# A change to a kernel

A Trainium2 kernel in raw Bass. Each change is traced through the code before it is run; then its result is given, and at the end why.

## The inputs

From the reference program:

~~~python
D_MODEL = 1024
BATCH = 1
SEQ = 512
DEPTH = 1
CHUNK = 64
MAX_STREAM_CHUNKS = 64
POOL_WINDOWS = (2, 4, 8, 16)
POOL_GROUPS = len(POOL_WINDOWS)
D_POOL = D_MODEL // 2
POOL_GW = D_POOL // POOL_GROUPS
D_CONV = D_MODEL // 2
CONV_WIDTH = 31
N_HEADS = 8
QK_NOPE = 64
QK_ROPE = 32
V_HEAD = 64
Q_LORA = 384
KV_LORA = 256
ROPE_THETA = 10000.0
Q_BLOCK = 128
N_BRANCH = 3
OFF_CONV = D_POOL
OFF_Q = OFF_CONV + 2 * D_CONV
OFF_KV = OFF_Q + Q_LORA
OFF_KR = OFF_KV + KV_LORA
OFF_GATE = OFF_KR + QK_ROPE
D_IN = OFF_GATE + N_BRANCH * D_MODEL
IN_SPLITS = (OFF_CONV, OFF_Q, OFF_KV, OFF_KR, OFF_GATE)
N_EXPERTS = 16
N_GROUPS = 4
EXPERTS_PER_GROUP = N_EXPERTS // N_GROUPS
TOPK_GROUPS = 1
TOP_K = 2
D_EXPERT = 512
MOE_BLOCK = 128
D_PLE = 256
DEEPNORM_ALPHA = (2 * DEPTH) ** 0.25
DEEPNORM_BETA = (8 * DEPTH) ** -0.25
LN_EPS = 1e-5
RMS_EPS = 1e-6
DEPTH_2 = 2
N_EVEN = (DEPTH_2 + 1) // 2
N_ODD = DEPTH_2 // 2
ALPHA = (2 * DEPTH_2) ** 0.25
BETA = (8 * DEPTH_2) ** -0.25
def setup_inputs(seed=0):
    out = dict(first_inputs(seed))
    for name, value in second_inputs(seed + 1).items():
        if name != "x":
            out[name + "_2"] = value
    return out
def setup_inputs(seed=0):
    import zlib
    import numpy as np
    out = dict(_drawn_inputs(seed))
    spreads = {}
    factors = {'conv_ln_b': 3.173,
     'q_norm_g': 5.097,
     'kv_norm_g': 4.255,
     'ssm_conv_b_2': 8.0,
     'ssm_d_2': 3.714,
     'ssm_norm_g_2': 8.0,
     'ffn_conv_b_2': 8.0}
    for name, (base, spread) in spreads.items():
        noise = np.random.default_rng([zlib.crc32(name.encode()), seed]).standard_normal(out[name].shape)
        drawn = base * np.exp(spread * noise) if base else spread * noise
        out[name] = jnp.asarray(drawn.astype(out[name].dtype))
    for name, factor in factors.items():
        out[name] = (out[name] * factor).astype(out[name].dtype)
    return out
~~~

## The kernel

This version passes the check below. Parts that the changes do not touch are left out, as marked.

~~~python
from contextlib import ExitStack
import numpy as np
import concourse.bass as bass
from concourse import mybir
F32 = mybir.dt.float32
I32 = mybir.dt.int32
ALU = mybir.AluOpType
ACT = mybir.ActivationFunctionType
AX = mybir.AxisListType
P = 128
S = 512
D = 1024
C8 = D // P
NT = S // P
NS = 4
SLAB = 8
# ... lines 17 to 20 left out
EXPERTS, FE, TOPK = 16, 512, 2
NEEDED = EXPERTS + (TOPK * S - EXPERTS) // P
NB = (NEEDED + 1) // 2 * 2 + 2
MORE_ROUNDS = (NB - 4) // 2
LEAST = (TOPK * S // P + 1) // 2 * 2
ALPHA1 = 2.0 ** 0.25
ALPHA2 = 4.0 ** 0.25
SSM_H, SSM_P, SSM_N = 16, 64, 128
FOX_H = 16
FF = 2816
FT = FF // P
NEG = -1e30
# ... lines 33 to 43 stand in the diff
def starts(rows, k):
    out, at = {}, 0
    for row in rows:
        out[row[0]] = at
        at += row[k]
    return out, at
SLAB0, NSLABS = starts(STAGES, 1)
T0, _ = starts(STAGES, 2)
A0, _ = starts(AUX, 1)
# ... lines 53 to 58 left out
       ("lnf1_g", 8), ("lnf1_b", 8), ("dt_bias", 1), ("a_log", 1), ("b_f", 1), ("router_bias", 16),
       ("router", 128), ("w_dt", 128), ("w_f", 128), ("pool_w", 512)]
PAR0, NPAR = starts(PAR, 1)
CST = [("ident", 128), ("ones", 128), ("mean_p", 128), ("mean_d", 128), ("mask_fox", 128), ("mask_mla", 128), ("mask_ssd", 128), ("invcnt", 64),
       ("before", 128), ("iota", NB), ("tokens", 4),
       ("invfreq", 1), ("sign", 1), ("ln_eps", 1), ("rms_eps", 1), ("zero", 1), ("one", 1), ("halfpi", 1)]
# ... lines 65 to 70 stand in the diff
           DTV=29712, DTE=30224, ACS=30736, TK=31248)
FFN = dict(G=0, PAD=11264, T=13320, SUMS=24576, E=28672)
FOX = dict(QH=0, KH=8192, V=16384, O=20480, PTS=24576, QB=25856, VB=26880, F=27392)
ARENA = 32800
class Count:
    def __init__(self, sem):
        self.sem, self.n, self.i, self.per = sem, 0, None, 0
    def inc(self, ins):
        ins.then_inc(self.sem, 1)
        self.n += 1
    def now(self, back=0):
        return self.n - back if self.i is None else self.i * self.per + (self.n - self.first * self.per - back)
    def enter(self, i, per, first=0):
        self.i, self.per, self.base, self.first = i, per, self.n, first
# ... lines 85 to 87 left out
def lin(i, per, base):
    return base if i is None else i * per + base
def one(ap):
    return ap.rearrange("p o n -> p (o n)")
def build(nc, w_stream, x, p, positions, par, cst, sel16, x_tok, slot_tok, y_slots, out):
    with ExitStack() as ctx:
        def sb(name, cols, dt=F32):
            return ctx.enter_context(nc.sbuf_tensor(name, [P, cols], dt))
        def sem(name):
            return ctx.enter_context(nc.semaphore(name))
        ring = sb("ring", NS * SLAB * P)
        Xt, Rt, SQt = sb("X", C8 * S), sb("R", C8 * S), sb("SQ", C8 * S)
        X, R, SQ = (t[:, :].rearrange("p (c s) -> p c s", s=S) for t in (Xt, Rt, SQt))
        part = sb("part", NPAR)
        cstt = sb("cstt", NCST)
        STD, RSTD = sb("STD", S), sb("RSTD", S)
        stat = sb("stat", 64)
        arena = sb("arena", ARENA)
# ... lines 106 to 111 stand in the diff
        squares_added = sem("squares_added")
        constants_loaded, x_loaded = sem("constants_loaded"), [sem(f"x_loaded{h}") for h in range(2)]
        loaded, p_loaded, sel_loaded = sem("loaded"), sem("p_loaded"), sem("sel_loaded")
        dve_step, act_step = sem("dve_step"), sem("act_step")
        ln_centred, ln_rstd, ln_scaled = sem("ln_centred"), sem("ln_rstd"), sem("ln_scaled")
        ln_squared, ln_done = sem("ln_squared"), sem("ln_done")
        r_centred, r_squared, r_sums, r_mean2, r_var, r_std, r_scaled, x_done = (
            sem(n) for n in ("r_centred", "r_squared", "r_sums", "r_mean2", "r_var", "r_std", "r_scaled", "x_done"))
        conv_in, pads_zero, pool_mixed, rope_q, k_rope, k_rope_in = (
            sem("conv_in"), sem("pads_zero"), sem("pool_mixed"), sem("rope_q"), sem("k_rope"), sem("k_rope_in"))
        att_q, att_v, att_masked, att_max, att_nm, att_rs, att_prob = (
            sem(n) for n in ("att_q", "att_v", "att_masked", "att_max", "att_nm", "att_rs", "att_prob"))
        merged, resid = sem("merged"), sem("resid")
        routed, xtok_sent, slots_known, experts_known, ints, table_zero, table_set, table_read = (
            sem(n) for n in ("routed", "xtok_sent", "slots_known", "experts_known", "ints", "table_zero", "table_set",
                             "table_read"))
        tok_sum, y_filled = sem("tok_sum"), sem("y_filled")
        xg_loaded, yo_sent = [sem(f"xg_loaded{n}") for n in range(2)], [sem(f"yo_sent{n}") for n in range(2)]
        yg_loaded = [sem(f"yg_loaded{n}") for n in range(2 * NT)]
        sc_in, sc_y, xbc_conv, xbc_done, dt_e, dt_ln, a_neg, dt_ready = (
            sem(n) for n in ("sc_in", "sc_y", "xbc_conv", "xbc_done", "dt_e", "dt_ln", "a_neg", "dt_ready"))
        ssd_dx, ssd_prev, ssd_l, ssd_e, ssd_m, ssd_d, ssd_u, dte = (
            sem(n) for n in ("ssd_dx", "ssd_prev", "ssd_l", "ssd_e", "ssd_m", "ssd_d", "ssd_u", "dte"))
        ffn_conv, ffn_g, ffn_silu = sem("ffn_conv"), sem("ffn_g"), sem("ffn_silu")
        st_prod, st_copy, st_sum, st_out, st_weights, st_inputs = (
            sem(n) for n in ("st_prod", "st_copy", "st_sum", "st_out", "st_weights", "st_inputs"))
        f_e, f_ln, f_cum, f_rows, f_ones = (sem(n) for n in ("f_e", "f_ln", "f_cum", "f_rows", "f_ones"))
        out_done = sem("out_done")
# ... lines 140 to 147 left out
        def ar(at, n, w=S, rows=slice(0, P)):
            return arena[rows, at:at + n * w].rearrange("p (c s) -> p c s", s=w)
        ident, ones, mean_p, mean_d = cm("ident"), cm("ones"), cm("mean_p"), cm("mean_d")
        _m, _o, _s, _x, _f = MIX, MOE, SSM, FOX, FFN
# ... lines 152 to 155 left out
        CQ, CKV, KT = ar(_m["CQ"], 3), ar(_m["CKV"], 2), ar(_m["KT"], 2)
# ... lines 157 to 159 left out
        XG, XST, YO = ar(_o["XG"], 2, D), ar(_o["XST"], 2 * C8, P), ar(_o["YO"], 2, D)
        SGB, ACTB, ACTT = (arena[:, _o[n]:_o[n] + S] for n in ("SGB", "ACTB", "ACTT"))
        PG, XTK, YG, MT = ar(_o["PG"], 8), ar(_o["XTK"], 4, D), ar(_o["YG"], 2 * NT, D), ar(_o["MT"], 4, D)
        PLE = ar(_o["PLE"], 2)
        SEL, AFF, CMP, RANK, KEEP, GSC, WTOK = (
            arena[:, _o["SEL"] + a:_o["SEL"] + b] for a, b in
            ((0, 128), (128, 256), (256, 512), (512, 576), (576, 640), (640, 656), (656, 720)))
        DEST, DTMP, CNT, BEND, BSTART, BCMP, BEXP = (
            arena[:, _o["SEL"] + a:_o["SEL"] + b] for a, b in
            ((720, 784), (784, 848), (848, 912), (912, 928), (928, 944), (944, 944 + 16 * NB),
             (944 + 16 * NB, 944 + 17 * NB)))
        RTMP = arena[:, _o["SEL"] + 944 + 17 * NB:_o["SEL"] + 944 + 17 * NB + MORE_ROUNDS]
        RCNT = arena[:, _o["SEL"] + 960 + 17 * NB:_o["SEL"] + 961 + 17 * NB]
        MISC = _o["SEL"] + 961 + 17 * NB
        DMM, DWT, KIN = arena[:, MISC:MISC + 8], arena[:, MISC + 8:MISC + 16], arena[:, MISC + 16:MISC + 80]
        DI, TOKI, BEI, ROUNDS, IDX, ZI = (
# ... lines 176 to 197 stand in the diff
        DTB = ar(_s["DT"], 6)
        DT, DTE, ACS, TK = (arena[:, _s[n]:_s[n] + S] for n in ("DTV", "DTE", "ACS", "TK"))
        IN1, IN2, XA = R[:, 0:2], R[:, 2:4], R[:, 4:8]
        CHP, XP = ar(_s["T"], 2, 514), ar(_s["T"] + 1028, 4, 515)
        FIRST = ar(_s["DT"], 4)
        EB, LB, MB, CSB = R[:, 0:2], R[:, 2:4], R[:, 4:6], R[:, 6:8]
        G, FP, TF = ar(_f["G"], FT), ar(_f["PAD"], 4, 514), ar(_f["T"], 4)
        H = S // 2
        SUMS = {stage: arena[:, at:at + 4096].rearrange("p (b q n) -> p b q n", b=2, q=4)
                for stage, at in (("s_in", _s["SUMS"]), ("up0", _f["SUMS"]), ("up1", _f["SUMS"]))}
        PROD = {stage: arena[:, at:at + H] for stage, at in (("s_in", _s["CB"]), ("up0", _f["E"]), ("up1", _f["E"]))}
        TS = SQt[:, :].rearrange("p (q k s) -> p q k s", q=4, k=4)
        XE = Xt[:, :].rearrange("p (k o s) -> p k o s", o=2, s=S)
        PLAIN = {"s_in": 0, "up0": 2, "up1": 2}
# ... lines 212 to 220 left out
        def st_at(kind, stage, p, n, i=None):
            per, each = dict(prod=(7, 2), copy=(3, 0), sum=(2, 0), out=(3, 2), weights=(1, 0))[kind]
            plain = PLAIN[stage]
            base = ST[stage][kind] + each * plain + per * (p - plain) + n
# ... lines 225 to 227 left out
        def pair_block(slab, q, k):
            at = ((slab + q // 2) % NS) * SLAB * P + (4 * (q % 2) + k) * P
# ... lines 230 to 244 left out
        NORMS = {}
        total = dict(centred=0, n=0, scaled=0, squared=0)
        def norm(name, c, src, dst, g, b, eps, fn=ACT.Identity, sq=SQ):
            last = {"ln2": A0["mout"]}.get(name, 0) + C8 - 1
            index = sum(m["summed"] for m in NORMS.values()) + 1
# ... lines 250 to 266 left out
        HALF = (slice(0, H), slice(H, S))
# ... lines 268 to 278 left out
        def norm_done(name, k=None):
            return NORMS[name]["scaled"] + (NORMS[name]["c"] if k is None else k + 1)
        def conv_gate_tile(m):
            return T0["branch"] + 32 + (m if m < 2 else 2 * m)
        def conv_proj_tile(m):
            return T0["branch"] + 32 + (2 + m if m < 2 else 2 * m + 1)
        block = ctx.enter_context(nc.Block())
        def m_ready(eng, t, i=None, per=0):
            eng.wait_ge(m_full, lin(i, per, t + 1))
        def a_ready(eng, t, i=None, per=0):
            eng.wait_ge(a_full, lin(i, per, t + 1))
        def m_read(eng, t, i=None, per=0):
# ... lines 291 to 296 stand in the diff
            return bank[4 + t % 4]
        @block.sync
        def _(sp):
            sp.dma_start(cstt[:, :], cst).then_inc(constants_loaded, 16)
            for h in range(2):
                sp.dma_start(X[:, 4 * h:4 * h + 4], x[h * S:(h + 1) * S].rearrange("(c p) s -> p c s", p=P))\
                    .then_inc(x_loaded[h], 16)
            sp.dma_start(part[:, :], par).then_inc(loaded, 16)
            sp.dma_start(KR.bitcast(I32), positions).then_inc(loaded, 16)
            def load(slab, row, i=None, per=0):
                if slab >= NS:
                    sp.wait_ge(slab_used, lin(i, per, slab - NS + 1))
                src = w_stream[row] if isinstance(row, int) else w_stream[bass.ds(row, 1)].rearrange("o p n -> p (o n)")
                sp.dma_start(ring[:, (slab % NS) * SLAB * P:(slab % NS + 1) * SLAB * P], src)\
                    .then_inc(slab_full[slab % NS], 16)
            def run(first, last, back):
                rounds = (last - first) // NS
                with sp.Fori(0, rounds) as i:
                    for slab in range(first, first + NS):
                        load(slab, i * NS + (slab - back), i, NS)
                for slab in range(first + rounds * NS, last):
                    load(slab, slab - back)
# ... lines 319 to 346 stand in the diff
                    sp.dma_start(out[k * P:(k + 1) * P, HALF[h]], X[:, k, HALF[h]]).then_inc(out_done, 16)
            sp.wait_ge(out_done, 2 * 16 * C8)
        @block.tensor
        def _(pe):
            st = dict(n=0, b=0, pending=False)
            def weights(width=1, i=None, per=0):
                if st["b"] == 0:
                    slab = st["n"]
                    pe.wait_ge(slab_full[slab % NS], lin(i, 16 * per // NS, 16 * (slab // NS + 1)))
                    st["pending"] = slab > 0
                at = ((st["n"] % NS) * SLAB + st["b"]) * P
                st["b"] += width
                if st["b"] == SLAB:
                    st["b"], st["n"] = 0, st["n"] + 1
                return ring[:, at:at + width * P]
            def signal(ins, final=None):
                if final is not None:
                    ins.then_inc(final, 1)
                elif st["pending"]:
                    ins.then_inc(slab_used, 1)
                    st["pending"] = False
            def tile(t, rhs, i=None, per_t=0, per_s=0, norm=None, ready=None, width=S, within=None):
                if t >= 4:
                    m_read(pe, t - 4, i, per_t)
                for k, r in enumerate(rhs):
# ... lines 372 to 376 left out
                    mm = pe.matmul(mbank(t)[:, 0:width], w, r, start=(k == 0), stop=(k == len(rhs) - 1))
# ... lines 378 to 380 left out
            def loop(rounds, tiles, slabs, body):
                n0 = st["n"]
# ... lines 383 to 386 left out
            def stats(name, waits=(), between=None):
# ... lines 388 to 391 left out
                if n["ln"]:
# ... lines 393 to 395 left out
                    for k, v in enumerate(src):
# ... lines 397 to 400 left out
                        mm = pe.matmul(abank(t)[:, :], ones, v, start=(k == 0), stop=(k == len(src) - 1))
# ... lines 402 to 408 left out
                for k in range(c):
# ... lines 410 to 413 left out
                    mm = pe.matmul(abank(t)[:, :], ones, n["sq"][:, k], start=(k == 0), stop=(k == c - 1))
# ... lines 415 to 445 left out
            def four_by_halves(t0, name, first, second):
                n0 = st["n"]
                for h in range(2):
                    for j in range(4):
                        t, slab = t0 + j, n0 + j
# ... lines 451 to 453 left out
                        for k in range(C8):
                            if j == 0:
                                pe.wait_ge(*done(name, h, k))
                            at = ((slab % NS) * SLAB + k) * P
                            mm = pe.matmul(mbank(t)[:, HALF[h]], ring[:, at:at + P], X[:, k, HALF[h]],
# ... lines 459 to 468 left out
            def attention(name):
# ... lines 470 to 481 left out
                def values(h, i=None):
# ... lines 483 to 485 left out
                    for n, blocks in enumerate((((0, 0), (1, 0), (2, 0), (3, 0)), ((1, 1), (2, 1), (3, 1)),
                                                ((2, 2), (3, 2), (3, 3)))):
                        a_read(pe, t + n - 4, i, per)
                        for m, (q, k) in enumerate(blocks):
                            tr = pe.transpose(abank(t + n)[:, m * P:(m + 1) * P],
# ... lines 491 to 494 left out
                    for k, at in enumerate((0, 512, 896, 1152)):
                        if k < 3:
                            a_read(pe, t + k, i, per)
                        mm = pe.matmul(abank(t + 3)[0:64, k * P:S], a["VB"][:, 4 * (h % 2) + k, :],
# ... lines 499 to 525 left out
            for k in range(2):
                w = weights(4)
                for t in range(NT):
                    mm = pe.matmul(mbank(T0["uv"] + t)[:, :], CKV[:, k, t * P:(t + 1) * P], w,
# ... lines 530 to 541 left out
            def branch(i):
# ... lines 543 to 559 left out
            def route(q):
# ... lines 561 to 563 left out
                for k in range(C8):
                    if q in (0, 2):
                        pe.wait_ge(*done("ln1", q // 2, k))
                    mm = pe.matmul(abank(t)[:, 16 * q:16 * q + 16], X[:, k, q * P:(q + 1) * P],
# ... lines 568 to 570 left out
            def x_by_token():
                for q in range(NT):
                    for half in range(2):
                        t = A0["xtok1"] + 2 * q + half
                        a_read(pe, t - 4)
                        for j in range(4):
                            tr = pe.transpose(abank(t)[:, j * P:(j + 1) * P], X[:, 4 * half + j, q * P:(q + 1) * P],
                                              ident)
                        tr.then_inc(a_full, 1)
# ... lines 580 to 588 left out
            for m in range(4, C8):
                tile(T0["pg"] + m, Xr)
                if m == 5:
                    t = A0["count"]
                    pe.wait_ge(routed, 1)
                    a_read(pe, t - 4)
                    for q in range(NT):
                        for r in range(q + 1):
                            pe.matmul(abank(t)[:, 16 * q:16 * q + 16], cm("before") if r == q else ones,
                                      KIN[:, 16 * r:16 * r + 16], start=(r == 0), stop=(r == q))
                    for r in range(NT):
# ... lines 600 to 642 stand in the diff
            up(0, 1)
# ... lines 644 to 660 stand in the diff
            for k in range(C8):
                t = A0["mout"] + k
                a_read(pe, t - 4)
                for q in range(NT):
                    pe.wait_ge(tok_sum, q + 1)
                    tr = pe.transpose(abank(t)[:, q * P:(q + 1) * P], MT[:, q, k * P:(k + 1) * P], ident)
                tr.then_inc(a_full, 1)
            stats("ln2", [(resid, 1)])
            t = A0["dt"]
            a_read(pe, t - 4)
            for k in range(C8):
                pe.wait_ge(ln_done, norm_done("ln2", k))
                mm = pe.matmul(abank(t)[0:16, :], pmat("w_dt", k, 16), X[:, k], start=(k == 0), stop=(k == C8 - 1))
            mm.then_inc(a_full, 1)
            def seven_products(stage, norm):
                n0, plain, t0 = st["n"], PLAIN[stage], ST[stage]["inputs"]
# ... lines 677 to 683 left out
                def eight_products():
                    for h in range(2):
                        for n in range(4):
                            slab = n0 + 2 * (n // 2)
# ... lines 688 to 692 left out
                            for k in range(C8):
# ... lines 694 to 696 left out
                                mm = pe.matmul(st_bank(stage, n)[:, HALF[h]], pair_block(slab, q, k // 2),
# ... lines 698 to 704 left out
                def pair(p, i, first=False):
                    slab = n0 + 2 * p
                    def total(q, k):
                        return SUMS[stage][:, p % 2, q, k * P:(k + 1) * P]
                    def product(out, w, v, start, used=0, normed=False, between=None):
                        for k in range(4):
# ... lines 711 to 714 left out
                            mm = pe.matmul(out, w(k), v(k), start=start and k == 0, stop=k == 3,
# ... lines 716 to 755 left out
            def sout_first(n):
# ... lines 757 to 761 left out
                for k in range(C8):
                    mm = pe.matmul(mbank(t)[:, :], weights(1), YY[:, k], start=(k == 0), stop=(n < 4 and k == C8 - 1))
                    signal(mm, m_full if n < 4 and k == C8 - 1 else None)
            def sout_more(m, g):
                t = T0["sout"] + 4 + m
                for k in range(4):
                    w = weights(1)
                    pe.wait_ge(ln_done, norm_done(f"grms{g}", k))
                    mm = pe.matmul(mbank(t)[:, :], w, YY[:, 8 + 4 * g + k], start=False, stop=(g == 1 and k == 3))
# ... lines 771 to 774 left out
            for n, src in enumerate((ACS, DT, DTE)):
                for c in range(NT):
                    tr = pe.transpose(abank(t)[:, 64 * n + 16 * c:64 * n + 16 * c + 16],
# ... lines 778 to 781 left out
            for g in range(2):
                t = A0["btok"] + g
                a_read(pe, t - 4)
                for c in range(NT):
                    tr = pe.transpose(abank(t)[:, c * P:(c + 1) * P], XBC[:, 8 + g, c * P:(c + 1) * P], ident)
                tr.then_inc(a_full, 1)
            for c in range(NT):
                for g in range(2):
                    t = A0["xtok"] + 2 * c + g
                    a_read(pe, t - 4)
                    for j in range(4):
                        tr = pe.transpose(abank(t)[:, j * P:(j + 1) * P], XBC[:, 4 * g + j, c * P:(c + 1) * P], ident)
                    tr.then_inc(a_full, 1)
            for g in range(2):
                t = A0["cb"] + g
                a_read(pe, t - 4)
                for c in range(NT):
                    cs = slice(c * P, (c + 1) * P)
                    mm = pe.matmul(abank(t)[:, cs], XBC[:, 8 + g, cs], XBC[:, 10 + g, cs], start=True, stop=True)
# ... lines 801 to 821 left out
            for j in range(C8):
# ... lines 823 to 833 left out
                for c in range(NT):
                    cs = slice(c * P, (c + 1) * P)
                    for h in (2 * j, 2 * j + 1):
                        r = slice(64 * (h % 2), 64 * (h % 2) + 64)
                        mm = pe.matmul(abank(t)[r, cs], XDT[:, c, h * 64:h * 64 + 64], MB[:, h % 2, cs],
                                       start=True, stop=(c == 0))
                    for h in (2 * j, 2 * j + 1):
                        r = slice(64 * (h % 2), 64 * (h % 2) + 64)
                        f = slice((h % 8) * 64, (h % 8) * 64 + 64)
                        if c:
                            mm = pe.matmul(abank(t)[r, cs], SQ[:, 2 * (c - 1) + h // 8, f], CSB[:, h % 2, cs],
# ... lines 845 to 889 left out
        def _(act):
# ... lines 891 to 1034 left out
            with act.Fori(0, 2) as i:
                for m in range(C8):
# ... lines 1037 to 1039 left out
                    act.activation(MSG[:, m % 2], mbank(t)[:, :], ACT.Sigmoid,
                                   bias=part[:, bass.ds(i * 8 + (PAR0["b_gate"] + m), 1)]).then_inc(m_out[t % 4], 1)
            def conv_gate(m):
                t = conv_gate_tile(m)
                m_read(act, conv_proj_tile(m - 2) if m >= 2 else T0["branch"] + 29 + 2 * m)
                m_ready(act, t)
                act.activation(MSG[:, m % 2], mbank(t)[:, :], ACT.Sigmoid, bias=pc("b_gate", 16 + m))\
                    .then_inc(m_out[t % 4], 1)
# ... lines 1048 to 1053 left out
            act.activation(AFF[:, 0:64], abank(t)[:, 0:64], ACT.Sigmoid).then_inc(a_out[t % 4], 1)
            for q in range(NT):
                for half in range(2):
                    t = A0["xtok1"] + 2 * q + half
                    a_ready(act, t)
                    act.activation(XTK[:, q, half * S:(half + 1) * S], abank(t)[:, :], ACT.Copy)\
                        .then_inc(a_out[t % 4], 1)
            for n in range(4, 8):
                a_read(act, A0["xtok1"] + n)
            act.dma_start(x_tok.rearrange("(q p) d -> p q d", p=P), XTK).then_inc(xtok_sent, 16)
            for m in range(C8):
                t = T0["pg"] + m
                m_ready(act, t)
# ... lines 1067 to 1089 stand in the diff
            silu(1)
            finish(0)
            silu(2)
            finish(1)
            silu(3)
            finish(2)
            rounds = rounds_to_run(act)
            with act.Fori(0, rounds) as i:
                silu(4, i)
# ... lines 1099 to 1108 stand in the diff
                a_ready(act, t)
                act.activation(b[0:16, 0], abank(t)[0:16, :], ACT.Identity, bias=pc(bias, 0, slice(0, 16)))\
                    .then_inc(a_out[t % 4], 1)
            def log1p_exp(b, n):
                act.wait_ge(dt_ln, 2 * n + 1)
# ... lines 1114 to 1117 left out
            def to_ends():
                act.wait_ge(dte, 1)
                for c in range(NT):
                    last = ACS[0:16, (c + 1) * P - 1:(c + 1) * P]
# ... lines 1122 to 1124 left out
            def copies(stage, p, i=None):
                a, e, b, c = (st_bank(stage, n)[:, 0:H] for n in range(4))
                act.wait_ge(st_prod, st_at("prod", stage, p, 1, i))
                act.activation(b, a, ACT.Copy).then_inc(st_copy, 1)
                act.wait_ge(st_prod, st_at("prod", stage, p, 2, i))
                act.activation(PROD[stage], e, ACT.Copy).then_inc(st_copy, 1)
                act.wait_ge(st_prod, st_at("prod", stage, p, 3, i))
                act.activation(c, b, ACT.Copy).then_inc(st_copy, 1)
# ... lines 1133 to 1266 left out
        def _(dve):
# ... lines 1268 to 1270 left out
            def norm_dve(name):
                n = NORMS[name]
                t = A0[name]
                if n["ln"]:
                    a_ready(dve, t)
                    for k in range(n["c"]):
                        ins = dve.scalar_tensor_tensor(out=n["src"][:, k], in0=abank(t)[:, :],
# ... lines 1278 to 1337 left out
            def add_up(k):
                if k:
                    sync()
                    ins = dve.tensor_tensor(SQ[:, 0], R[:, 0] if k == 1 else SQ[:, 0], R[:, k], ALU.add)
# ... lines 1342 to 1372 left out
            def residual_norm(name):
# ... lines 1374 to 1378 left out
                def shift(m):
                    if name == "lnm0" and m >= 4:
                        ins = dve.tensor_tensor(base(m), base(m), abank(t0)[:, :], ALU.subtract)
                    else:
                        ins = dve.scalar_tensor_tensor(out=base(m), in0=base(m), scalar=alpha, in1=abank(t0)[:, :],
# ... lines 1384 to 1400 left out
                def add_square(m, h):
# ... lines 1402 to 1404 left out
                    ins = dve.tensor_tensor(SUMSQ[:, cs], SUMSQ[:, cs], square_of(m)[:, cs], ALU.add)
# ... lines 1406 to 1416 left out
                def centre(h):
                    t, cs = t0 + 1 + 2 * h, HALF[h]
                    for k in range(C8):
                        ins = dve.tensor_tensor(R[:, k, cs], R[:, k, cs], abank(t)[:, 0:H], ALU.subtract)
# ... lines 1421 to 1659 left out
            for q in range(NT):
                c = slice(16 * q, 16 * q + 16)
                ins = dve.scalar_tensor_tensor(out=DEST[:, c], in0=BSTART, scalar=float(P), in1=abank(t)[:, c],
# ... lines 1663 to 1665 left out
            ins.then_inc(a_out[t % 4], 1)
            sync()
            a_read(dve, t)
            dve.tensor_scalar(BEI, BEXP, float(EXPERTS - 1), None, ALU.min).then_inc(experts_known, 1)
# ... lines 1670 to 1681 left out
                    step.inc(dve.scalar_tensor_tensor(out=CMP[:, 64 * n + 16 * q:64 * n + 16 * q + 16], in0=DEST[:, c],
                                                      scalar=DMM[:, 4 * n + q:4 * n + q + 1], in1=WTOK[:, c],
                                                      op0=ALU.is_equal, op1=ALU.mult))
            sync()
            step.inc(dve.tensor_reduce(DWT, CMP[:, 0:128].rearrange("p (q e) -> p q e", e=16), AX.X, ALU.add))
# ... lines 1687 to 1710 stand in the diff
                half_out(b - 1, i)
            x_evacuate(0)
            x_evacuate(1)
            product(0)
            block_of_slots(1)
            block_of_slots(2)
            block_of_slots(3)
            rounds = rounds_to_run(dve)
# ... lines 1719 to 1727 stand in the diff
                m_ready(dve, t)
                dve.tensor_tensor(PG[:, m], PG[:, m], mbank(t)[:, :], ALU.mult).then_inc(m_out[t % 4], 1)
                m_read(dve, t)
                step.inc(dve.scalar_tensor_tensor(out=R[:, m], in0=X[:, m], scalar=ALPHA1, in1=PG[:, m],
                                                  op0=ALU.mult, op1=ALU.add))
            def token_outputs(q):
                for n in range(2):
                    dve.wait_ge(yg_loaded[2 * q + n], 16)
                    y, w = YG[:, 2 * q + n], DWT[:, 4 * n + q:4 * n + q + 1]
                    if n == 0:
                        step.inc(dve.tensor_scalar(MT[:, q], y, w, None, ALU.mult))
# ... lines 1739 to 1748 left out
            for k in range(C8):
# ... lines 1750 to 1753 left out
                dve.tensor_tensor(R[:, k], R[:, k], abank(t)[:, :], ALU.add).then_inc(a_out[t % 4], 1)
# ... lines 1755 to 1840 left out
            for q in range(6):
                shared_sums("s_in", 12 + q, XP[:, 2 * (q % 2) + 1, 3 + H:3 + S])
                tiles_ready("s_in", 12 + q)
                for t in (2 * q, 2 * q + 1):
# ... lines 1845 to 1848 left out
                    for j in (2, 1, 0):
                        sync()
                        ins = dve.scalar_tensor_tensor(out=XA[:, t % 4], in0=XP[:, t % 4, j:j + S],
# ... lines 1852 to 1996 left out
        def _(pool):
            def attention(name):
                a = ATT[name]
                def copies(h, i=None):
# ... lines 2001 to 2004 left out
                    pool.wait_ge(att_q, lin(i, 2, a["h0"] + h + 1))
                    if h >= 2 or i is not None:
                        pool.wait_ge(a_full, lin(i, 8, A0[name] + 4 * (h - 2) + 4))
                    at = h * 64 if i is None else None
                    v = a["V"][:, :, at:at + 64] if i is None else a["V"][:, :, bass.ds(i * 128 + h * 64, 64)]
                    pool.tensor_copy(a["VB"][:, 4 * (h % 2):4 * (h % 2) + 4, :], v).then_inc(att_v, 1)
                    pool.wait_ge(att_v, lin(i, 2, a["h0"] + h + 1))
# ... lines 2012 to 2028 left out
            for n in range(2 * NT):
                pool.indirect_dma_start(slot_tok, bass.IndirectOffsetOnAxis(ap=DI[:, n:n + 1], axis=0),
                                        TOKI[:, n % NT:n % NT + 1], None).then_inc(table_set, 16)
            pool.wait_ge(table_set, 16 * 2 * NT)
            pool.dma_start(IDX, slot_tok.rearrange("(b p) o -> p (b o)", p=P), allow_slow_non_contiguous=True)\
# ... lines 2034 to 2049 stand in the diff
                    pool.indirect_dma_start(YG[:, g], None, y_slots.rearrange("b p d -> (b p) d"),
                                            bass.IndirectOffsetOnAxis(ap=DI[:, 4 * n + q:4 * n + q + 1], axis=0))\
                        .then_inc(yg_loaded[g], 16)
            pool.wait_ge(a_full, A0["ln2"])
            pool.dma_start(SEL16[0:16, :], sel16).then_inc(sel_loaded, 16)
            pool.wait_ge(xbc_done, 12)
            for h in range(SSM_H):
                pool.wait_ge(ssd_u, h + 1)
                if h >= 2:
                    a_ready(pool, pair_tile(h // 2 - 1))
# ... lines 2060 to 2083 left out
def _stream(a):
# ... lines 2085 to 2116 left out
    for at in (0, 4 * D, 3 * D):
# ... lines 2118 to 2127 left out
    def ffn(i):
        up = a["ffn_w_up_2"][i]
        r = []
        for m in range(FT):
            r += _pair(up, m * P, FF + m * P)
        return r + _last_again(_tiles(a["ffn_w_down_2"][i]))
    b += ffn(0)
# ... lines 2135 to 2141 stand in the diff
        out[n // SLAB, :, n % SLAB] = x
    return out.reshape(rows, P, SLAB * P)
def _params(a):
    part = np.zeros((P, NPAR), np.float32)
    def put(name, v):
        part[:v.shape[0], PAR0[name]:PAR0[name] + v.shape[1]] = v
# ... lines 2148 to 2173 left out
    def rows(w):
# ... lines 2175 to 2227 left out
~~~

## The check

Each version is built for the chip and then run in the instruction-level simulator with its race detector on. The run must end, and the outputs must be finite and agree with the reference within bounds. A version can fail by a data race, a semaphore race, a deadlock, NaN or inf, wrong values, a read of memory that it has not written, or a refusal by the build. The simulator fills memory that was never written with NaN and refuses most reads of bytes that still belong to an earlier tile.

## Change 1, to the kernel above

~~~diff
--- before.py
+++ after.py
@@ -33,11 +33,11 @@
 TWO_PI = 2.0 * np.pi
 MAGIC = 1.5 * 2.0 ** 23
 STAGES = [("in", 19, 19), ("uq", 3, 8), ("uk", 1, 4), ("uv", 1, 4), ("att", 0, 4 * HEADS1),
-          ("branch", 36, 48), ("wout", 12, 12), ("pg", 8, 8), ("moe", 12 * NB, 4 * NB), ("pp", 2, 8),
+          ("branch", 36, 48), ("wout", 12, 12), ("pg", 8, 8), ("pp", 2, 8),
           ("s_in", 44, 0), ("sout", 20, 16), ("up0", 44, 0), ("down0", 33, 12), ("fqk", 16, 16), ("fv", 8, 8),
           ("fatt", 0, 4 * FOX_H), ("fout", 12, 12), ("up1", 44, 0), ("down1", 33, 12)]
 AUX = [("ln_in", 2), ("qrms", 1), ("kvrms", 1), ("poolw", 4), ("att", 4 * HEADS1), ("convln", 2), ("ln1", 5),
-       ("route", 1), ("xtok1", 8), ("count", 1), ("moe", 4 * NB + 3), ("mout", 8), ("ln2", 2),
+       ("route", 1), ("xtok1", 8), ("count", 1), ("mout", 8), ("ln2", 2),
        ("dt", 1), ("acst", 1), ("btok", 2), ("xtok", 8), ("cb", 2),
        ("state", 6), ("head", 25), ("grms1", 1), ("lnm0", 5), ("lnf0", 5), ("f", 1),
        ("fatt", 4 * FOX_H), ("lnm1", 5), ("lnf1", 5)]
@@ -65,6 +65,7 @@
 CST0, NCST = starts(CST, 1)
 MIX = dict(ZB=0, ZP=6144, UP=8320, PW=10432, CQ=11488, CKV=13024, KT=14048, KR=15072, COS=15584,
            SIN=16096, QH=16608, KH=20704, V=24800, RT=26848, QB=27872, VB=28896, PTS=29408, SG=30688, MG=16608)
+ES = 12
 MOE = dict(XG=0, XST=2048, YO=4096, SGB=6144, ACTB=6656, ACTT=7168, PG=7680, XTK=11776, SEL=15872, MT=17920,
            YG=22016, PLE=31712)
 SSM = dict(ZS=0, XBC=4096, Y=10240, SUMS=14336, T=18432, BT=18432, XDT=19456, ONE=23568, CB=25616, DT=26640,
@@ -106,6 +107,9 @@
         bank = [ctx.enter_context(nc.psum_tensor(f"bank{i}", [P, S], F32)) for i in range(8)]
         slab_full = [sem(f"slab_full{i}") for i in range(NS)]
         slab_used = sem("slab_used")
+        e_full, e_used = [sem(f"e_full{i}") for i in range(ES)], sem("e_used")
+        e_mfull, e_afull, x_index = sem("e_mfull"), sem("e_afull"), sem("x_index")
+        e_mout, e_aout = [sem(f"e_mout{i}") for i in range(4)], [sem(f"e_aout{i}") for i in range(4)]
         m_full, a_full = sem("m_full"), sem("a_full")
         m_out = [sem(f"m_out{i}") for i in range(4)]
         a_out = [sem(f"a_out{i}") for i in range(4)]
@@ -176,22 +180,24 @@
             arena[:, MISC + a:MISC + b].bitcast(I32) for a, b in
             ((80, 88), (88, 92), (92, 92 + NB), (92 + NB, 93 + NB), (93 + NB, 94 + 2 * NB),
              (94 + 2 * NB, 95 + 3 * NB)))
+        LAST = 3
         def gate_tile(b):
-            return T0["moe"] + (4 * b - 2 if b else 0)
-        def down_tile(b):
-            return T0["moe"] + (4 * b + 4 if b < NB - 1 else 4 * NB - 2)
+            return 4 * b - 2 if b else 0
+        def down_tile(b, last=False):
+            return 4 * b + (2 if last else 4)
         def xt_tile(b):
-            return A0["moe"] + (4 * b - 1 if b >= 2 else 3 * b)
+            return 4 * b - 1 if b >= 2 else 3 * b
         def actt_tile(b):
-            return A0["moe"] + 4 * b + 6
+            return 4 * b + 6
+        def up_slab(b):
+            return 12 * b - 4 if b else 0
+        def down_slab(b, last=False):
+            return 12 * b + (8 if last else 16)
+        ERING = arena[:, _o["MT"]:_o["MT"] + ES * SLAB * P]
+        XIDX = arena[:, MISC + 95 + 3 * NB:MISC + 97 + 3 * NB].bitcast(I32)
         def rounds_to_run(eng):
             eng.wait_ge(experts_known, 1)
             return eng.value_load(ROUNDS[0:1, 0:1], min_val=(LEAST - 4) // 2, max_val=MORE_ROUNDS - 1)
-        def count_skipped(eng, rounds, counts):
-            with eng.Fori(rounds, MORE_ROUNDS) as i:
-                for s, each, base in counts:
-                    eng.wait_ge(s, i * each + base)
-                    eng.sem_inc(s, each)
         ZS, XBC, BT, CBS = ar(_s["ZS"], 8), ar(_s["XBC"], 12), ar(_s["BT"], 2), ar(_s["CB"], 2)
         XDT, DX, SEL16 = ar(_s["XDT"], 4, 1024), R[:, 0:6], arena[:, _s["ONE"]:_s["ONE"] + 2048]
         YY = ar(_s["Y"], 16)
@@ -291,6 +297,14 @@
             eng.wait_ge(m_out[t % 4], lin(i, per // 4, t // 4 + 1))
         def a_read(eng, t, i=None, per=0):
             eng.wait_ge(a_out[t % 4], lin(i, per // 4, t // 4 + 1))
+        def em_ready(eng, t, i=None):
+            eng.wait_ge(e_mfull, lin(i, 8, t + 1))
+        def ea_ready(eng, t, i=None):
+            eng.wait_ge(e_afull, lin(i, 8, t + 1))
+        def em_read(eng, t, i=None):
+            eng.wait_ge(e_mout[t % 4], lin(i, 2, t // 4 + 1))
+        def ea_read(eng, t, i=None):
+            eng.wait_ge(e_aout[t % 4], lin(i, 2, t // 4 + 1))
         def mbank(t):
             return bank[t % 4]
         def abank(t):
@@ -319,28 +333,34 @@
             for slab in range(NS):
                 load(slab, slab)
             sp.dma_start(PLE, p.rearrange("(c p) s -> p c s", p=P)).then_inc(p_loaded, 16)
-            m0 = SLAB0["moe"]
+            m0 = SLAB0["pp"]
             run(NS, m0, 0)
             def expert(b, i=None, k=0):
                 col = BEI[0:1, b:b + 1] if i is None else BEI[0:1, bass.ds(i * 2 + k, 1)]
                 return sp.value_load(col, min_val=0, max_val=EXPERTS - 1)
-            def loads(b, e, part_, at, i=None):
-                for j in range(8 if part_ == "up" else 4):
-                    row = e * 12 + (m0 + j + (0 if part_ == "up" else 8))
-                    load(m0 + at + j, row, i, 24)
+            def loads(e, slab0, n, row0, i=None):
+                for j in range(n):
+                    slab = slab0 + j
+                    if slab >= ES:
+                        sp.wait_ge(e_used, lin(i, 24, slab - ES + 1))
+                    row = e * 12 + (m0 + row0 + j)
+                    sp.dma_start(ERING[:, (slab % ES) * SLAB * P:(slab % ES + 1) * SLAB * P],
+                                 w_stream[bass.ds(row, 1)].rearrange("o p n -> p (o n)"))\
+                        .then_inc(e_full[slab % ES], 16)
             rounds = rounds_to_run(sp)
-            loads(0, expert(0), "up", 0)
+            loads(expert(0), up_slab(0), 8, 0)
             for b in (1, 2, 3):
-                loads(b, expert(b), "up", 12 * b - 4)
-                loads(b - 1, expert(b - 1), "down", 12 * b + 4)
+                loads(expert(b), up_slab(b), 8, 0)
+                loads(expert(b - 1), down_slab(b - 1), 4, 8)
+            back = -12 * EXPERTS
+            for slab in range(m0, m0 + NS):
+                load(slab, slab - back)
             with sp.Fori(0, rounds) as i:
                 for b in (4, 5):
-                    loads(b, expert(b, i, b), "up", 12 * b - 4, i)
-                    loads(b - 1, expert(b - 1, i, b - 1), "down", 12 * b + 4, i)
-            before = m0 + 44
-            count_skipped(sp, rounds, [(slab_full[n], 6 * 16, 16 * ((before - n + NS - 1) // NS)) for n in range(NS)])
-            loads(NB - 1, expert(3, rounds, 3), "down", 12 * NB - 4)
-            run(SLAB0["pp"], NSLABS, 12 * (NB - EXPERTS))
+                    loads(expert(b, i, b), up_slab(b), 8, 0, i)
+                    loads(expert(b - 1, i, b - 1), down_slab(b - 1), 4, 8, i)
+            loads(expert(LAST, rounds, LAST), down_slab(LAST, True), 4, 8, rounds)
+            run(m0 + NS, NSLABS, back)
             for h in range(2):
                 for k in range(C8):
                     sp.wait_ge(*done("lnf1", h, k))
@@ -600,43 +620,56 @@
                         mm = pe.matmul(abank(t)[:, 64:80], ones, KIN[:, 16 * r:16 * r + 16],
                                        start=(r == 0), stop=(r == NT - 1))
                     mm.then_inc(a_full, 1)
-            def wide(t, lhs, i=None):
-                m_read(pe, t - 4, i, 8)
+            def wide(t, lhs, slab0, i=None):
+                if t >= 4:
+                    em_read(pe, t - 4, i)
                 for k, w_ in enumerate(lhs):
-                    w = weights(4, i, 24)
-                    mm = pe.matmul(mbank(t)[:, :], w_, w, start=(k == 0), stop=(k == len(lhs) - 1))
-                    signal(mm, m_full if k == len(lhs) - 1 else None)
+                    slab = slab0 + k // 2
+                    if k % 2 == 0:
+                        pe.wait_ge(e_full[slab % ES], lin(i, 32, 16 * (slab // ES + 1)))
+                    at = (slab % ES) * SLAB * P + (k % 2) * S
+                    mm = pe.matmul(bank[t % 4][:, :], w_, ERING[:, at:at + S], start=(k == 0), stop=(k == len(lhs) - 1))
+                    if k % 2 == 0 and slab > 0:
+                        mm.then_inc(e_used, 1)
+                mm.then_inc(e_mfull, 1)
             def x_transposes(b, i=None):
                 pe.wait_ge(xg_loaded[b % 2], lin(i, 16, 16 * (b // 2 + 1)))
                 for n in range(3):
                     t = xt_tile(b) + n
-                    a_read(pe, t - 4, i, 8)
+                    if t >= 4:
+                        ea_read(pe, t - 4, i)
                     for j in range(3 * n, min(3 * n + 3, C8)):
                         tr = pe.transpose(abank(t)[:, (j - 3 * n) * P:(j - 3 * n + 1) * P],
                                           XG[:, b % 2, j * P:(j + 1) * P], ident)
-                    tr.then_inc(a_full, 1)
+                    tr.then_inc(e_afull, 1)
             def act_transposes(b, i=None):
                 t = actt_tile(b)
-                m_read(pe, gate_tile(b) + 1, i, 8)
-                a_read(pe, t - 4, i, 8)
+                em_read(pe, gate_tile(b) + 1, i)
+                ea_read(pe, t - 4, i)
                 for j in range(4):
                     tr = pe.transpose(abank(t)[:, j * P:(j + 1) * P], ACTB[:, j * P:(j + 1) * P], ident)
-                tr.then_inc(a_full, 1)
+                tr.then_inc(e_afull, 1)
             def up(b, half, i=None):
                 if half == 0:
                     for n in range(3):
-                        a_read(pe, xt_tile(b) + n, i, 8)
-                wide(gate_tile(b) + half, [XST[:, C8 * (b % 2) + k] for k in range(C8)], i)
-            def down(b, i=None):
-                a_read(pe, actt_tile(b), i, 8)
+                        ea_read(pe, xt_tile(b) + n, i)
+                wide(gate_tile(b) + half, [XST[:, C8 * (b % 2) + k] for k in range(C8)], up_slab(b) + 4 * half, i)
+            def down(b, i=None, last=False):
+                ea_read(pe, actt_tile(b), i)
                 for half in range(2):
-                    wide(down_tile(b) + half, [ACTT[:, k * P:(k + 1) * P] for k in range(4)], i)
+                    wide(down_tile(b, last) + half, [ACTT[:, k * P:(k + 1) * P] for k in range(4)],
+                         down_slab(b, last) + 2 * half, i)
             def block_of_slots(b, i=None):
                 up(b, 0, i)
                 act_transposes(b - 1, i)
                 x_transposes(b + 1, i)
                 up(b, 1, i)
                 down(b - 1, i)
+            for m in range(4, C8):
+                m_read(pe, T0["pg"] + m)
+            for n in range(5, C8):
+                a_read(pe, A0["xtok1"] + n)
+            a_read(pe, A0["count"])
             x_transposes(0)
             up(0, 0)
             x_transposes(1)
@@ -644,17 +677,14 @@
             block_of_slots(1)
             block_of_slots(2)
             block_of_slots(3)
-            n0 = st["n"]
             rounds = rounds_to_run(pe)
             with pe.Fori(0, rounds) as i:
                 block_of_slots(4, i)
                 block_of_slots(5, i)
-            assert st["n"] == n0 + 24 and st["b"] == 0
-            st["n"] = n0 + 24 * MORE_ROUNDS
-            count_skipped(pe, rounds, [(m_full, 8, T0["moe"] + 14), (a_full, 8, A0["moe"] + 18),
-                                       (slab_used, 24, SLAB0["moe"] + 43)])
-            act_transposes(NB - 1)
-            down(NB - 1)
+            act_transposes(LAST, rounds)
+            down(LAST, rounds, True)
+            for n in range(4):
+                em_read(pe, down_tile(LAST, True) - 2 + n, rounds)
             pe.wait_ge(p_loaded, 16)
             for m in range(C8):
                 tile(T0["pp"] + m, [PLE[:, k] for k in range(2)])
@@ -1067,23 +1097,21 @@
                 act.activation(PG[:, m], mbank(t)[:, :], ACT.Sigmoid).then_inc(m_out[t % 4], 1)
             def silu(b, i=None):
                 t = gate_tile(b)
-                if b or i is not None:
-                    m_read(act, gate_tile(b - 1) + 1, i, 8)
-                m_ready(act, t, i, 8)
-                act.activation(SGB, mbank(t)[:, :], ACT.Silu).then_inc(m_out[t % 4], 1)
-            def finish(b, i=None, rounds=None):
+                if b:
+                    em_read(act, gate_tile(b - 1) + 1, i)
+                em_ready(act, t, i)
+                act.activation(SGB, bank[t % 4][:, :], ACT.Silu).then_inc(e_mout[t % 4], 1)
+            def finish(b, i=None, last=False):
                 t = actt_tile(b)
-                a_ready(act, t, i, 8)
-                act.activation(ACTT, abank(t)[:, :], ACT.Copy).then_inc(a_out[t % 4], 1)
-                t = down_tile(b)
-                if b >= 2 or i is not None:
-                    act.wait_ge(yo_sent[b % 2], lin(i, 16, 16 * (b // 2)) if b >= 2 else i * 16)
-                m_ready(act, t, i, 8)
-                act.activation(YO[:, b % 2, 0:S], mbank(t)[:, :], ACT.Copy).then_inc(m_out[t % 4], 1)
-                m_read(act, t, i, 8)
-                m_read(act, t + 1, i, 8)
-                if rounds is not None:
-                    i, b = rounds, 3
+                ea_ready(act, t, i)
+                act.activation(ACTT, abank(t)[:, :], ACT.Copy).then_inc(e_aout[t % 4], 1)
+                t = down_tile(b, last)
+                if b >= 2:
+                    act.wait_ge(yo_sent[b % 2], lin(i, 16, 16 * (b // 2)))
+                em_ready(act, t, i)
+                act.activation(YO[:, b % 2, 0:S], bank[t % 4][:, :], ACT.Copy).then_inc(e_mout[t % 4], 1)
+                em_read(act, t, i)
+                em_read(act, t + 1, i)
                 dst = y_slots[b] if i is None else y_slots[bass.ds(i * 2 + b, 1)].rearrange("o p d -> p (o d)")
                 act.dma_start(dst, YO[:, b % 2]).then_inc(yo_sent[b % 2], 16)
             silu(0)
@@ -1099,10 +1127,7 @@
                 finish(3, i)
                 silu(5, i)
                 finish(4, i)
-            count_skipped(act, rounds, [(m_out[t % 4], 2, t // 4 + 1) for t in (gate_tile(3), down_tile(2))] +
-                          [(a_out[actt_tile(2) % 4], 2, actt_tile(2) // 4 + 1),
-                           (yo_sent[0], 16, 32), (yo_sent[1], 16, 16)])
-            finish(NB - 1, None, rounds)
+            finish(LAST, rounds, True)
             norm_act("ln2")
             def log1p_in(b, src_tile, bias):
                 t = A0[src_tile]
@@ -1687,24 +1712,24 @@
             def x_evacuate(b, i=None):
                 for n in range(3):
                     t = xt_tile(b) + n
-                    a_ready(dve, t, i, 8)
+                    ea_ready(dve, t, i)
                     w = min(3, C8 - 3 * n)
                     at = C8 * (b % 2) + 3 * n
                     dve.tensor_copy(XST[:, at:at + w], abank(t)[:, 0:w * P].rearrange("p (k s) -> p k s", s=P))\
-                        .then_inc(a_out[t % 4], 1)
+                        .then_inc(e_aout[t % 4], 1)
             def product(b, i=None):
                 t = gate_tile(b) + 1
-                m_read(dve, t - 1, i, 8)
-                m_ready(dve, t, i, 8)
-                if b or i is not None:
-                    a_ready(dve, actt_tile(b - 1), i, 8)
-                dve.tensor_tensor(ACTB, mbank(t)[:, :], SGB, ALU.mult).then_inc(m_out[t % 4], 1)
-            def half_out(b, i=None):
-                t = down_tile(b) + 1
+                em_read(dve, t - 1, i)
+                em_ready(dve, t, i)
+                if b:
+                    ea_ready(dve, actt_tile(b - 1), i)
+                dve.tensor_tensor(ACTB, bank[t % 4][:, :], SGB, ALU.mult).then_inc(e_mout[t % 4], 1)
+            def half_out(b, i=None, last=False):
+                t = down_tile(b, last) + 1
                 if b >= 2:
                     dve.wait_ge(yo_sent[b % 2], lin(i, 16, 16 * (b // 2)))
-                m_ready(dve, t, i, 8)
-                dve.tensor_copy(YO[:, b % 2, S:D], mbank(t)[:, :]).then_inc(m_out[t % 4], 1)
+                em_ready(dve, t, i)
+                dve.tensor_copy(YO[:, b % 2, S:D], bank[t % 4][:, :]).then_inc(e_mout[t % 4], 1)
             def block_of_slots(b, i=None):
                 x_evacuate(b + 1, i)
                 product(b, i)
@@ -1719,9 +1744,7 @@
             with dve.Fori(0, rounds) as i:
                 block_of_slots(4, i)
                 block_of_slots(5, i)
-            count_skipped(dve, rounds, [(m_out[t % 4], 2, t // 4 + 1) for t in (gate_tile(3) + 1, down_tile(2) + 1)] +
-                          [(a_out[t % 4], 2, t // 4 + 1) for t in range(xt_tile(4), xt_tile(4) + 3)])
-            half_out(NB - 1)
+            half_out(LAST, rounds, True)
             def ple(m):
                 t = T0["pp"] + m
                 m_read(dve, T0["pg"] + m)
@@ -2034,16 +2057,27 @@
                 .then_inc(table_read, 16)
             pool.wait_ge(table_read, 16)
             pool.wait_ge(xtok_sent, 16)
-            for b in range(NB - 1):
+            def gather(b, i=None):
                 if b >= 2:
-                    a_ready(pool, xt_tile(b - 2) + 2)
-                    pool.wait_ge(xg_loaded[b % 2], 16 * (b // 2))
+                    ea_ready(pool, xt_tile(b - 2) + 2, i)
+                    pool.wait_ge(xg_loaded[b % 2], lin(i, 16, 16 * (b // 2)))
+                index = IDX[:, b:b + 1]
+                if i is not None:
+                    index = XIDX[:, b % 2:b % 2 + 1]
+                    pool.tensor_copy(index, IDX[:, bass.ds(i * 2 + b, 1)]).then_inc(x_index, 1)
+                    pool.wait_ge(x_index, i * 2 + (b - 4))
                 pool.indirect_dma_start(XG[:, b % 2], None, x_tok,
-                                        bass.IndirectOffsetOnAxis(ap=IDX[:, b:b + 1], axis=0))\
+                                        bass.IndirectOffsetOnAxis(ap=index, axis=0))\
                     .then_inc(xg_loaded[b % 2], 16)
+            for b in range(5):
+                gather(b)
+            rounds = rounds_to_run(pool)
+            with pool.Fori(0, rounds) as i:
+                gather(5, i)
+                gather(6, i)
             pool.wait_ge(y_filled, 16)
             for n in range(2):
-                pool.wait_ge(yo_sent[n], 16 * ((NB + 1 - n) // 2))
+                pool.wait_ge(yo_sent[n], lin(rounds, 16, 32))
             for q in range(NT):
                 for n in range(2):
                     g = 2 * q + n
@@ -2135,7 +2169,7 @@
     fox = a["fox_w_in_2"][0]
     b += _tiles(fox, 0, 2 * D) + _wide(fox[:, 2 * D:3 * D], 512) + _last_again(_tiles(a["fox_w_out_2"][0]))
     b += ffn(1)
-    rows = NSLABS - 12 * (NB - EXPERTS)
+    rows = NSLABS + 12 * EXPERTS
     assert len(b) == rows * SLAB, (len(b), rows * SLAB)
     out = np.empty((rows, P, SLAB, P), np.float32)
     for n, x in enumerate(b):
~~~

### Trace

1. Hunks in order.
 - `STAGES`/`AUX`: "moe" is removed, so the `T0`, `A0` and `SLAB0` numbering shifts after it.
 - `ES = 12`; new semaphores `e_full[12]`, `e_used`, `e_mfull`, `e_afull`, `x_index`, `e_mout[4]`, `e_aout[4]`.
 - Tile and slab helpers become relative; `ERING` starts at `MT`; `XIDX` follows `ZI`; `count_skipped` goes.
 - Helpers `em_*` and `ea_*`, with 8 tiles per trip.
 - SP: expert loads go to `ERING`; `load(m0..m0+3)` is placed before the `Fori`; `back = -12 * EXPERTS`.
 - PE: `wide` reads `ERING`; extra reads are awaited before and after; the last block uses `rounds`.
 - ACT and DVE: new semaphores, last block by `LAST, rounds`.
 - Pool: gathers for blocks 0 to 4, then a loop through `XIDX`; the final `yo_sent` wait uses `rounds`.
 - Stream rows: `NSLABS + 12 * EXPERTS`.

2. Sizes. `NEEDED` = 16 + 1008//128 = 23, `NB` = 26, `MORE_ROUNDS` = 11, `LEAST` = 8. `rounds_to_run` yields 2 to 10, so the loop always runs at least twice. `MISC` = 15872+961+442 = 17275. `XIDX` spans 17448 to 17450, past `ZI`'s end at 17448 and below `MT` = 17920. `ERING` spans 17920 to 30208, over `MT` and `YG` exactly, and below `PLE` = 31712.

3. Do `MT`/`YG` writes meet live `ERING` reads? `YG` gathers follow `pool.wait_ge(yo_sent[n], lin(rounds, 16, 32))`. Parity 0 has blocks 0, 2 and then one per trip; parity 1 has block 1, one per trip, and the last. Both total 32+16R. The final store needs both halves of the final down product, so PE has finished with the ring. `MT` is written after `yg_loaded`. That overlap is closed. Before the ring, the bytes belong to mixing buffers; SP's first load follows `experts_known`, which depends on the count after `ln1`. The last mixing products precede it.

4. Main tiles on PE: gate 0,1; 2,3; down 4,5; gate 6,7; down 8,9; gate 10,11; down 12,13. A trip makes 14 to 21. The last down is `4 * 3 + 2` = 14 plus 8R. The order matches `e_mfull`, eight per trip, and each `e_mout` gains two. The numbering is consistent.

5. Aux tiles: 0-2, 3-5, 6, 7-9, 10, 11-13, 14, 15-17; a trip makes 18, 19-21, 22, 23-25; the last is 18+8R. `ea_read(pe, t - 4, i)` for t = 19 at trip 0 waits `e_aout[3]` >= 4, met by tiles 3, 7, 11, 15. Entry into the new numbering waits for pg tiles 4-7, xtok1 tiles 5-7 and count, covering all eight banks.

6. Expert slabs: up0 0-7, up1 8-15, down0 16-19, up2 20-27, down1 28-31, up3 32-39, down2 40-43. A trip takes 44-67, and the last down takes 44-47 plus 24R. Since 24 is twice 12, each slot gains 32 per trip, as `lin(i, 32, ...)` says. `e_used` reaches s at the first matmul of slab s, because slab 0 is skipped. A reload of slab s waits for s-11, after slab s-12 has been read. Can two loads of one slot mix their increments? No: PE awaited the earlier load before `e_used` could reach that value.

7. Pool gathers. Block 5 in trip i waits `e_afull` >= 8i+14 (xt tile 13) and `xg_loaded[1]` >= 16i+32, then overwrites `XIDX` column 1. The previous parity-1 gather is complete, so its offsets are free. `x_index` after this copy is 2i+1, and after block 6 it is 2i+2; the waits agree. The highest index column is 9*2+6 = 24, inside `IDX`. PE awaits 16i+48 for block 5, the third parity-1 gather at i = 0. This area closes.

8. Dense ring on SP. With "moe" gone, `SLAB0["pp"]` = 19+3+1+1+0+36+12+8 = 80 = `m0`. `run(NS, m0, 0)` covers 4 to 79. Row numbers: experts use rows 80 to 271, and pp begins at 80+192, matching `slab-back`. The row arithmetic holds.

9. What do the four new early loads wait for? `load` runs `sp.wait_ge(slab_used, lin(i, per, slab - NS + 1))`:
 - slab 80 needs 77
 - slab 81 needs 78
 - slab 82 needs 79
 - slab 83 needs 80

10. Who raises `slab_used` to 80? `weights` sets `st["pending"] = slab > 0` when a slab starts, and `signal` increments once at its first nonfinal matmul. After slab s starts this way, the count is s. The removed line corroborates this: in `(slab_used, 24, SLAB0["moe"]+43)` the base is the count after exactly 44 moe slabs, whose last index is m0+43. A higher count would also have let earlier loads overwrite unread slabs. After pg's last slab, 79, the count is therefore 79. Some signal lines in earlier stages are left out, but this baseline fixes their total.

11. Does anything in the expert part raise it? The new `wide` increments `e_used` and `e_mfull` only. The next `weights` call after pg is `tile(T0["pp"] + m, ...)`, placed after PE's `Fori`, `act_transposes(LAST, rounds)` and `down(LAST, rounds, True)`. Slab 80's first matmul is the 80th increment.

12. Can PE reach that matmul? SP has issued expert slabs 0 to 43, then stops inside `for slab in range(m0, m0 + NS)` at slab 83, before its own `Fori`. Trip 0 on PE starts `up(4, 0, 0)` at slab 44, slot 8, and needs `e_full[8]` >= 16*(3+1) = 64. Slabs 8, 20 and 32 supplied 48. Slab 44 is loaded only in SP's loop. SP waits for PE's pp matmul, and PE waits for SP's slab 44.

13. Can another queue release either? All `e_full` loads are issued by SP, and `slab_used` comes from PE. R is at least 2, so the loop cannot be skipped; even the last down would need slab 44. The cycle holds on every schedule. Slab 80 itself could be prefetched safely; the one-slab lag of `slab_used` makes slab 83 impossible at that point.

14. Remaining places. ACT and DVE tile waits match steps 4 and 5. At the end PE awaits main tiles 12 to 15 plus 8R, covering all four main banks. The xt tiles of the unused block are evacuated by DVE before it raises `tok_sum`, which PE awaits before `mout` transposes. No earlier certain race shows.

15. Ranking: the SP/PE circular wait is certain and stops the run in the first dynamic trip. No printed line gives an earlier failure. The forecast is a deadlock, with SP at `slab_used` >= 80 and PE at `e_full[8]` >= 64.

Verdict before the run: it deadlocks (chance of passing: 3 in 100).

### Result

The version deadlocked.

~~~text
DeadlockException: Deadlock detected!
simulate(): machine quiescent with 39 timeline(s) still parked — deadlock:
  core 0 I-12899: parked on SemWait { wait: SyncWait { sync_type: semaphore, id: 119, ant_name: Some("e_afull"), wait_mode: sem_ge_reg, wait_value: None, wait_reg: Some("Pool_tmp_12367") }, receive_overhead_ns: 8 }
  core 0 I-2470: parked on SemWait { wait: SyncWait { sync_type: semaphore, id: 113, ant_name: Some("e_full8"), wait_mode: sem_ge_reg, wait_value: None, wait_reg: Some("PE_tmp_2467") }, receive_overhead_ns: 29 }
  core 0 I-543: parked on SemWait { wait: SyncWait { sync_type: semaphore, id: 104, ant_name: Some("slab_used"), wait_mode: sem_ge_imm, wait_value: Some(80), wait_reg: None }, receive_overhead_ns: 0 }
  core 0 I-6457: parked on SemWait { wait: SyncWait { sync_type: semaphore, id: 118, ant_name: Some("e_mfull"), wait_mode: sem_ge_reg, wait_value: None, wait_reg: Some("Activation_tmp_6454") }, receive_overhead_ns: 8 }
[cut]
~~~

## Trying a fix

Steps 9 to 13 of the trace found this fault. SP is parked at `slab_used` >= 80 for slab 83, and PE at `e_full8`, waiting for slab 44. A repair can defer slab 83 until after the last expert load while keeping slabs 80 to 82 early.

~~~diff
--- before.py
+++ after.py
@@ -354,5 +354,5 @@
                 loads(expert(b - 1), down_slab(b - 1), 4, 8)
             back = -12 * EXPERTS
-            for slab in range(m0, m0 + NS):
+            for slab in range(m0, m0 + NS - 1):
                 load(slab, slab - back)
             with sp.Fori(0, rounds) as i:
@@ -361,5 +361,5 @@
                     loads(expert(b - 1, i, b - 1), down_slab(b - 1), 4, 8, i)
             loads(expert(LAST, rounds, LAST), down_slab(LAST, True), 4, 8, rounds)
-            run(m0 + NS, NSLABS, back)
+            run(m0 + NS - 1, NSLABS, back)
             for h in range(2):
                 for k in range(C8):
~~~

Slabs 80 to 82 need at most 79, which the last `pg` slab supplies, so SP reaches its `Fori` and loads slab 44. Slab 83 follows the last expert load, when PE can start slab 80. `run` accepts any start from NS on, and ring slot and row still follow the slab number. The new loop boundary skips and repeats nothing. The remaining risk is a hidden race or count error in the expert trips, which now run for the first time; their printed counts agree. Chance of passing: 85 in 100.

The patched version passed the check.

The run confirms that deferring slab 83 alone ends the deadlock; the patched version was not run on a chip. The patch cures the fault and adds no order beyond what the ring needs. It gives up one early load, slab 83, and keeps the other three ahead of the `Fori`. Moving all four loads behind the last expert load would also break the cycle, at the price of the whole prefetch.

## Why change 1 failed

The deciding rule is the code's own semaphore arithmetic: a load into the dense ring waits for `slab - NS + 1`, and PE's count is never above the number of the slab it has started, so at most NS - 1 slabs can be loaded beyond the last dense slab that PE has started. Before the change, the expert slabs ran through the same ring and raised the same count, and SP loaded the pp slabs only after them. A chip would hang too: the waits are unsatisfiable in any timing.

The trace in hindsight. The forecast was right, down to the two parked waits; the message prints the value 80 for `slab_used` but no value for `e_full8`. Steps 9 to 12 decided it, and they hold. Step 10 rested partly on left-out signal lines, but the removed `SLAB0["moe"]+43` fixed the count, and the parked wait for 80 confirms that it was not reached. Step 3's claim that the last mixing products precede the expert loads also rested partly on lines left out. The first run stopped before it could test the later expert trips; the patched version ran through them and passed, which agrees with the counts of steps 4 to 7.

To carry over. When a prefetch is moved ahead of a loop that no longer advances the ring's release counter, compare each load's wait value with the count the consumer can reach using only what was issued before that load. A counter that lags by one slab allows only NS - 1 loads ahead.
